# A change to a kernel

A Trainium2 kernel in Tile. Each change is traced through the code before it is run; then its result is given, and at the end why.

## The inputs

From the reference program:

~~~python
D_MODEL = 1024
BATCH = 1
SEQ = 512
DEPTH = 2
N_MIXERS = 2
N_LRU_LAYERS = (DEPTH + 1) // 2
N_FOX_LAYERS = DEPTH // 2
EPS = 1e-6
LRU_WIDTH = 1536
LRU_BLOCKS = 12
LRU_BLOCK_W = LRU_WIDTH // LRU_BLOCKS
CONV_WIDTH = 4
LRU_C = 8.0
FOX_HEADS = 16
FOX_HEAD_DIM = 64
FOX_WIDTH = FOX_HEADS * FOX_HEAD_DIM
Q_BLOCK = 128
NEG_INF = -1e30
D_CONV = D_MODEL
CONV_WIDTH_2 = 3
RET_HEADS = 4
RET_QK_DIM = 128
RET_V_DIM = 256
RET_QK = RET_HEADS * RET_QK_DIM
RET_V = RET_HEADS * RET_V_DIM
CHUNK = 128
ROPE_BASE = 10000.0
D_FF = 4 * D_MODEL
MAX_START = 1024
IN_SIZES = (D_CONV, D_CONV, D_CONV, RET_QK, RET_QK, RET_V, RET_V, D_MODEL, D_MODEL)
D_IN = 3 * D_CONV + 2 * RET_QK + 2 * RET_V + 2 * D_MODEL
_drawn_inputs = setup_inputs
def setup_inputs(seed=0):
    out = dict(first_inputs(seed))
    for name, value in second_inputs(seed + 1).items():
        if name != "x":
            out[name + "_2"] = value
    return out
def setup_inputs(seed=0):
    import zlib
    import numpy as np
    out = dict(_drawn_inputs(seed))
    spreads = {}
    factors = {'lru_ba': 8.0,
     'lru_bx': 8.0,
     'ret_norm_2': 7.135,
     'norm_final_2': 8.05,
     'norm_mlp_2': 3.457}
    for name, (base, spread) in spreads.items():
        noise = np.random.default_rng([zlib.crc32(name.encode()), seed]).standard_normal(out[name].shape)
        drawn = base * np.exp(spread * noise) if base else spread * noise
        out[name] = __import__('jax').numpy.asarray(drawn.astype(out[name].dtype))
    for name, factor in factors.items():
        out[name] = (out[name] * factor).astype(out[name].dtype)
    return out
~~~

## The kernel

This version passes the check below. Parts that the changes do not touch are left out, as marked.

~~~python
import math
from contextlib import ExitStack
import concourse.bass as bass
import concourse.tile as tile
from concourse import mybir
F32 = mybir.dt.float32
F32R = mybir.dt.float32r
BF16 = mybir.dt.bfloat16
I32 = mybir.dt.int32
AF = mybir.ActivationFunctionType
ALU = mybir.AluOpType
AX = mybir.AxisListType
P = 128
S = 512
D = 1024
KD = D // P
EPS = 1e-6
NEG = -1e30
LRU_W = 1536
LRU_B = 12
FOX_H = 16
RET_H = 4
FF = 4096
CONV_HALO = 3
PAIRS = (0, 4, 1, 5, 2, 6, 3, 7)
VEC = {}
# ... lines 27 to 38 left out
NVEC = _n
TR = 3
class Stream:
    def __init__(self, tc, raw, hi, lo, items, ahead):
        self.tc, self.nc, nc = tc, tc.nc, tc.nc
        self.nc, self.raw, self.hi, self.lo = nc, raw, hi, lo
        self.items, self.ahead = items, ahead
        self.done, self.taken = [], 0
        self.sums = self.sraw = None
    def _split(self, h, l, src):
        self.nc.scalar.copy(h, src)
        self.nc.vector.tensor_sub(l, src, h.bitcast(F32))
    def _emit_sums(self, i, s1, s2):
        nc, hw, nh = self.nc, KD * P, KD * P // 2
        pool = nc.gpsimd
        r1 = self.raw.tile([P, hw], F32, tag="wraw", name=f"wr{i}a")
        r2 = self.raw.tile([P, hw], F32, tag="wraw", name=f"wr{i}b")
# ... lines 56 to 59 left out
        def whole(names, src):
            h = self.hi.tile([P, hw], F32R, tag="whi", name=f"wh{i}{names[0]}")
            l = self.lo.tile([P, hw], F32R, tag="wlo", name=f"wl{i}{names[0]}")
            self._split(h, l, src)
            for n, nm in enumerate(names):
                c = slice(n * nh, (n + 1) * nh)
                out[nm] = tuple(t[:, c].rearrange("p (a b) -> p a b", b=P) for t in (h, l))
        def half(nm, src):
            h = self.sums.tile([P, nh], F32R, tag="shi", name=f"sh{i}{nm}")
            l = self.sums.tile([P, nh], F32R, tag="slo", name=f"sl{i}{nm}")
            self._split(h, l, src)
            out[nm] = tuple(t.rearrange("p (a b) -> p a b", b=P) for t in (h, l))
        def sraw(nm):
            return self.sraw.tile([P, nh], F32, tag="sraw", name=f"sr{i}{nm}")
# ... lines 74 to 86 left out
    def _emit(self):
# ... lines 88 to 93 left out
        r = self.raw.tile([P, KD * P], F32, tag="wraw", name=f"wr{i}")
        h = self.hi.tile([P, KD * P], F32R, tag="whi", name=f"wh{i}")
        l = self.lo.tile([P, KD * P], F32R, tag="wlo", name=f"wl{i}")
# ... lines 97 to 103 left out
    def prefetch(self, upto):
        while len(self.done) < min(len(self.items), upto):
            if self.items[len(self.done)][1] is None and self.sums is None:
                return
            self._emit()
    def next(self):
        ahead = 1 if self.items[self.taken][1] is None else self.ahead
        self.prefetch(self.taken + 1 + ahead)
        out = self.done[self.taken]
        self.done[self.taken] = None
        self.taken += 1
        return out
class Map:
    def __init__(self, **m):
        self.m = m
    def tile(self, shape, dtype, tag, name):
        pool, t = self.m[tag]
        return pool.tile(shape, dtype, tag=t, name=name)
def build(tc, A, out, dbg=None):
# ... lines 123 to 125 left out
    with ctx:
        ctx.enter_context(tc.manual_schedule(engines={mybir.EngineType.PE}))
        cst = ctx.enter_context(tc.tile_pool(name="cst", bufs=1))
        wraw = ctx.enter_context(tc.tile_pool(name="wraw", bufs=4))
        whi = ctx.enter_context(tc.tile_pool(name="whi", bufs=3))
        wlo = ctx.enter_context(tc.tile_pool(name="wlo", bufs=3))
        big = ctx.enter_context(tc.tile_pool(name="big", bufs=1))
        row = ctx.enter_context(tc.tile_pool(name="row", bufs=1))
        psp = ctx.enter_context(tc.tile_pool(name="psp", bufs=8, space=bass.MemoryType.PSUM))
        def psum(name):
            return psp.tile([P, S], F32, tag="ps", name=name)
        items = []
        def add(name, idx, a, b):
            items.append((A[name][idx], a, b))
# ... lines 140 to 145 left out
                add("lru_w_out", n - 7, 4, 256)
            if n > 1:
                add("lru_wab", n - 1, 2, P)
        add("lru_w_out", 4, 4, 256)
        add("lru_w_out", 5, 4, 256)
        add("lru_wab", LRU_B - 1, 2, P)
        for c in range(6, 12):
            add("lru_w_out", c, 4, 256)
        add("fox_f", 0, KD, 16)
        for p in range(8):
            for t in (0, 1, 3) if p else (0, 1):
                add("fox_w_in", t * 8 + p, KD, P)
            if p % 2 == 0:
                for kh in range(2):
                    add("fox_v", (p // 2) * 2 + kh, 4, 256)
            if p == 0:
                add("fox_w_in", 24, KD, P)
        for c in range(8):
            add("fox_w_out", c, 4, 256)
        for l in range(2):
            for h in range(RET_H):
                add(f"w_in{l}", 24 + h, KD, P)
                add(f"w_in{l}", 28 + h, KD, P)
                for kh in range(2):
                    add(f"w_v{l}", 2 * h + kh, 4, 256)
                add(f"w_in{l}", 40 + 2 * h, KD, P)
                add(f"w_in{l}", 41 + 2 * h, KD, P)
            for j in range(8):
                add(f"w_in{l}", 56 + j, KD, P)
            for j in range(8):
                add(f"w_ret_out{l}", j, KD, P)
            for j in range(8):
                for t in range(3):
                    add(f"w_in{l}", 8 * t + j, KD, P)
            add(f"w_in{l}", 48, KD, P)
            for j in range(8):
                if j < 7:
                    add(f"w_in{l}", 49 + j, KD, P)
                add(f"w_conv_out{l}", j, KD, P)
            for j in PAIRS:
                add(f"w_o{l}", j, KD, P)
            for g in range(4):
                for f in range(0, 8, 2):
                    items.append((A[f"w_up{l}"][8 * g + f], None, A[f"w_up{l}"][8 * g + f + 1]))
                for j in range(8):
                    add(f"w_down{l}", 8 * g + j, KD, P)
        W = Stream(tc, wraw, whi, wlo, items, 2)
        vec = cst.tile([P, NVEC], F32, name="vec")
        nc.sync.dma_start(vec, A["vec"])
        act.preload_act_table(AF.Exp)
        x = big.tile([P, KD, S], F32, name="x")
        nc.sync.dma_start(x[:, 0], A["xT"][:, 0])
        W.prefetch(1)
        for j in range(1, KD):
            nc.sync.dma_start(x[:, j], A["xT"][:, j])
        ident = cst.tile([P, P], F32, name="ident")
        nc.scalar.dma_start(ident, A["ident"])
        ones = cst.tile([P, P], F32R, name="ones")
        pool.memset(ones.bitcast(F32), 1.0)
        epsc = cst.tile([P, 1], F32, name="epsc")
        pool.memset(epsc, EPS)
        xH = big.tile([P, KD, S], F32R, name="xH")
        xL = big.tile([P, KD, S], F32R, name="xL")
        def v(name, j=0, w=1):
            o, n = VEC[name]
            return vec[:, o + j:o + j + w]
        def mm3(ps, wH, wL, aH, aL, start, stop):
            pe.matmul(ps, wH, aH, start=start, stop=False)
            pe.matmul(ps, wH, aL, start=False, stop=False)
            pe.matmul(ps, wL, aH, start=False, stop=stop)
        def proj(ps, wch, srcH=None, srcL=None, mid={}):
            h, l = wch
            srcH = xH if srcH is None else srcH
            srcL = xL if srcL is None else srcL
            for k in range(KD):
                mm3(ps, h[:, k], l[:, k], srcH[:, k], srcL[:, k], k == 0, k == KD - 1)
                if k in mid:
                    mid[k]()
            return ps
        def split(dH, dL, src):
            act.copy(dH, src)
            dve.tensor_sub(dL, src, dH.bitcast(F32))
        def rsqrt_row(dst, src, scale, tp, tag, load=True):
            shape = [P, src.shape[-1]]
            m = tp.tile(shape, F32, tag="rs_m", name=f"rsm_{tag}")
            t = tp.tile(shape, F32, tag="rs_t", name=f"rst_{tag}")
            if load:
                tc.keep_in_program_order(act.preload_act_table_set("natural_log_exp_and_others"))
            act.activation(t, src, AF.Ln, bias=epsc, scale=scale)
            dve.tensor_scalar(m, src, scale, EPS, ALU.mult, ALU.add)
            act.activation(dst, t, AF.Exp, scale=-0.5)
            dve.tensor_mul(t, dst, dst)
            dve.scalar_tensor_tensor(t, t, -0.5, m, ALU.mult, ALU.mult)
            dve.scalar_tensor_tensor(dst, t, 1.5, dst, ALU.add, ALU.mult)
        def colsum(acc, tp, tag):
            h = tp.tile([P, S], F32R, tag="cs_h", name=f"csh_{tag}")
            l = tp.tile([P, S], F32R, tag="cs_l", name=f"csl_{tag}")
            split(h, l, acc)
            ps = psum(f"cs_{tag}")
            pe.matmul(ps, ones, h, start=True, stop=False)
            pe.matmul(ps, ones, l, start=False, stop=True)
            return ps
        class Norm:
            def __init__(self, tag, tp, gain=None, gain2=None):
                self.tag, self.tp, self.gain, self.gain2 = tag, tp, gain, gain2
                self.cs = None
                self.acc = row.tile([P, S], F32, tag="nacc", name=f"nacc_{tag}")
                self.acc2 = row.tile([P, S], F32, tag="r2", name=f"nacc2_{tag}") if gain2 is not None else None
            def tile(self, j):
                if self.gain is not None:
                    g = self.gain[:, j:j + 1]
                    act.activation(xH[:, j], x[:, j], AF.Copy, scale=g)
                    dve.scalar_tensor_tensor(xL[:, j], x[:, j], g, xH[:, j].bitcast(F32), ALU.mult, ALU.subtract)
                for acc, scale in ((self.acc, 1.0), (self.acc2, self.gain2)):
                    if acc is None:
                        continue
                    sc = scale if isinstance(scale, float) else scale[:, j:j + 1]
                    if j == 0:
                        act.activation(acc, x[:, j], AF.Square, scale=sc)
                    else:
                        sq = self.tp.tile([P, S], F32, tag="nsq", name=f"nsq_{self.tag}_{j}")
                        act.activation(sq, x[:, j], AF.Square, scale=sc)
                        (dve if j > 5 and acc is self.acc2 else pool).tensor_add(acc, acc, sq)
            def sums(self, tp):
                self.cs = colsum(self.acc, tp, self.tag)
            def rows(self, tp):
                if self.cs is None:
                    self.sums(tp)
                r = row.tile([P, S], F32, tag="r", name=f"r_{self.tag}")
                rsqrt_row(r, self.cs, 1.0 / D, tp, self.tag)
                return r
        class PairNorm:
            def __init__(self, tag, tp, gain, TH, TL):
                self.n = Norm(tag, tp)
                self.gain, self.TH, self.TL, self.tp, self.tag = gain, TH, TL, tp, tag
                self.rows = self.n.rows
            def tile(self, j):
                self.n.tile(j)
                if j < 4:
                    S2 = S // 2
                    xa = self.xa = self.tp.tile([P, S], F32, tag="xga", name=f"xga_{self.tag}_{j}")
                    d = self.d = self.tp.tile([P, 4, S2], F32, tag="d", name=f"d_{self.tag}_{j}")
                    act.activation(xa, x[:, j], AF.Copy, scale=self.gain[:, j:j + 1])
                    split(xH[:, j, :S2], xL[:, j, :S2], xa[:, :S2])
                    dve.tensor_sub(d[:, 0], xa[:, S2:], xa[:, :S2])
                    return
                k, S2 = j - 4, S // 2
                xa, d = self.xa, self.d
                xb = self.tp.tile([P, S], F32, tag="xgb", name=f"xgb_{self.tag}_{k}")
                act.activation(xb, x[:, j], AF.Copy, scale=self.gain[:, j:j + 1])
                dve.tensor_sub(d[:, 1], xb[:, S2:], d[:, 0])
                split(self.TH[:, k, :2], self.TL[:, k, :2], d[:, :2])
                dve.tensor_sub(d[:, 2], xb[:, S2:], xa[:, S2:])
                dve.tensor_sub(d[:, 3], xb[:, :S2], d[:, 1])
                split(xH[:, j], xL[:, j], xb)
                split(self.TH[:, k, 2:], self.TL[:, k, 2:], d[:, 2:])
        def pair(tag, forms, cp, cs, first=False):
            w = W.next()
            S2 = S // 2
            ps = {}
            def prod(n, wn, xn, ks=range(4), stop=True):
                if n not in ps:
                    ps[n] = psum(f"{tag}_{n}")[:, :S2]
                h, l = w[wn]
                for k in ks:
                    bh, bl = forms[xn](k)
                    mm3(ps[n], h[:, k], l[:, k], bh, bl, k == 0, stop and k == 3)
            steps = ((1, "A11", "B11"), (2, "A12", "B21"), (5, "S1", "T1"), (6, "S2", "T2"))
            if first:
                for st in steps:
                    prod(*st, range(3), False)
                for st in steps:
                    prod(*st, range(3, 4))
            else:
                for st in steps:
                    prod(*st)
            s1 = cs.tile([P, S2], F32, tag="s1", name=f"s1_{tag}")
            s5 = cs.tile([P, S2], F32, tag="s5", name=f"s5_{tag}")
            z = cs.tile([P, S2], F32, tag="sz", name=f"sz_{tag}")
            c1 = cp.tile([P, S], F32, tag="c", name=f"c1_{tag}")
            c2 = cp.tile([P, S], F32, tag="c", name=f"c2_{tag}")
            act.copy(s1, ps[1])
            dve.tensor_add(c1[:, :S2], ps[2], s1)
            act.copy(s5, ps[5])
            dve.tensor_add(z, ps[6], s1)
            pool.tensor_add(s5, s5, z)
            prod(7, "S3", "T3")
            dve.tensor_add(z, ps[7], z)
            dve.tensor_add(c2[:, S2:], ps[7], s5)
            prod(3, "S4", "B22")
            dve.tensor_add(c1[:, S2:], ps[3], s5)
            prod(4, "A22", "T4")
            dve.tensor_add(c2[:, :S2], ps[4], z)
            return c1, c2
        def x_forms(TH, TL):
            S2 = S // 2
            f = {f"T{i + 1}": (lambda k, i=i: (TH[:, k, i], TL[:, k, i])) for i in range(4)}
            f["B11"] = lambda k: (xH[:, k, :S2], xL[:, k, :S2])
            f["B21"] = lambda k: (xH[:, 4 + k, :S2], xL[:, 4 + k, :S2])
            f["B22"] = lambda k: (xH[:, 4 + k, S2:], xL[:, 4 + k, S2:])
            return f
        def columns(r, tag):
            ps = psum(f"rc_{tag}")
            for b in range(4):
                pe.transpose(ps[:, b * P:(b + 1) * P], r[:, b * P:(b + 1) * P], ident)
            rc = row.tile([P, 4], F32, tag="rcol", name=f"rcol_{tag}")
            dve.tensor_copy(rc, ps.rearrange("p (b c) -> p b c", b=4)[:, :, 0])
            return rc
        def log1p_small(dst, e, tp, shape, tag):
            d = tp.tile(shape, F32, tag="lp_d", name=f"lpd_{tag}")
            s2 = tp.tile(shape, F32, tag="lp_s", name=f"lps_{tag}")
            dve.tensor_scalar(d, e, 2.0, None, ALU.add)
            dve.reciprocal(d, d)
            dve.tensor_mul(d, d, e)
            dve.tensor_mul(s2, d, d)
            dve.tensor_scalar(dst, s2, 1.0 / 15, None, ALU.mult)
            for c in (13, 11, 9, 7, 5, 3):
                dve.scalar_tensor_tensor(dst, dst, 1.0 / c, s2, ALU.add, ALU.mult)
            dve.scalar_tensor_tensor(dst, dst, 1.0, d, ALU.add, ALU.mult)
            dve.tensor_scalar(dst, dst, 2.0, None, ALU.mult)
        cosd = cst.tile([P, S], F32, name="cosd")
        sind = cst.tile([P, S], F32, name="sind")
        def trig():
# ... lines 369 to 380 left out
            MAGIC = 1.5 * 2 ** 23
            dve.tensor_scalar(kk, ang, 1.0 / tau, v("turn"), ALU.mult, ALU.add)
            dve.tensor_scalar(kk, kk, MAGIC, None, ALU.add)
            dve.tensor_scalar(kk, kk, MAGIC, None, ALU.subtract)
            for c in parts:
                    dve.scalar_tensor_tensor(ang, kk, -c, ang, ALU.mult, ALU.add)
# ... lines 387 to 392 left out
        with ExitStack() as lc:
            y1 = lc.enter_context(tc.tile_pool(name="l_y", bufs=8))
            t1 = lc.enter_context(tc.tile_pool(name="l_1", bufs=1))
            t2 = lc.enter_context(tc.tile_pool(name="l_2", bufs=2))
            t4 = lc.enter_context(tc.tile_pool(name="l_4", bufs=4))
            tn = Map(nsq=(t2, "sg"), cs_h=(t2, "xcH"), cs_l=(t2, "xcL"), rs_m=(t2, "a"), rs_t=(t2, "hs"))
            nrm = Norm("n0", tn, v("norm_g0", 0, 8))
            for j in range(KD):
                nrm.tile(j)
# ... lines 402 to 404 left out
            sp = cst.tile([P, 12], F32, name="sp")
            sp4 = cst.tile([P, 12], F32, name="sp4")
            sp8 = cst.tile([P, 12], F32, name="sp8")
            ap = v("lap", 0, 12)
            e = t1.tile([P, 12], F32, name="sp_e")
            dve.scalar_tensor_tensor(e, ap, -1.0, ap, ALU.mult, ALU.max)
            act.activation(e, e, AF.Exp, scale=-1.0)
            log1p_small(sp, e, t1, [P, 12], "sp")
            dve.tensor_scalar(e, ap, -1.0, 0.0, ALU.mult, ALU.max)
# ... lines 414 to 416 left out
            xbp = [t1.tile([P, CONV_HALO + S], F32, name=f"xbp{i}") for i in range(3)]
# ... lines 418 to 420 left out
            def lru_proj(n):
# ... lines 422 to 428 left out
                xc = t4.tile([P, S], F32, tag="xc", name=f"xc{n}")
# ... lines 430 to 432 left out
                xcH = t2.tile([P, S], F32R, tag="xcH", name=f"xcH{n}")
                xcL = t2.tile([P, S], F32R, tag="xcL", name=f"xcL{n}")
# ... lines 435 to 437 left out
                gt = t4.tile([P, S], F32, tag="gt", name=f"gt{n}")
# ... lines 439 to 441 left out
            def lru_gates(n):
                s = st[n]
                h, l = W.next()
                for i, nm in ((0, "psr"), (1, "psi")):
                    ps = psum(f"{nm}{n}")
                    mm3(ps, h[:, i], l[:, i], s["xcH"], s["xcL"], True, True)
                    s[nm] = ps
            def lru_tail(ns):
                for n in ns:
                    s = st[n]
                    rg = s["rg"] = t4.tile([P, S], F32, tag="rg", name=f"rg{n}")
                    ig = s["ig"] = t4.tile([P, S], F32, tag="ig", name=f"ig{n}")
                    sg = t2.tile([P, S], F32, tag="sg", name=f"sg{n}")
# ... lines 455 to 459 left out
                for n in ns:
                    s = st[n]
                    tau = s["tau"] = t4.tile([P, S], F32, tag="tau", name=f"tau{n}")
                    last = act.activation(tau, s["rg"], AF.Tanh, scale=sp4[:, n:n + 1]).ins
                for n in ns:
                    s = st[n]
                    with tc.issue_after(last):
                        exp = act.activation(s["rg"], s["rg"], AF.Exp, scale=sp8[:, n:n + 1]).ins
                    u, tau = s["rg"], s["tau"]
                    a = s["a"] = t2.tile([P, S], F32, tag="a", name=f"a{n}")
                    act.activation(u, u, AF.Copy, bias=0.5, scale=0.5)
                    dve.scalar_tensor_tensor(a, tau, -1.0, u, ALU.add, ALU.mult)
                    dve.scalar_tensor_tensor(u, a, 2.0, u, ALU.add, ALU.mult)
                    act.activation(a, u, AF.Copy, bias=-1.0, scale=2.0)
                for n in ns:
                    s = st[n]
                    s["sq"] = t2.tile([P, S], F32, tag="sg", name=f"sq{n}")
                    with tc.issue_after(exp):
                        act.activation(s["sq"], s["tau"], AF.Sqrt, scale=-1.0)
                for n in ns:
                    s = st[n]
                    b, hs = s["sq"], t2.tile([P, S], F32, tag="hs", name=f"hs{n}")
# ... lines 482 to 486 left out
                    yH[n] = y1.tile([P, S], F32R, tag="yH", name=f"yH{n}")
                    yL[n] = y1.tile([P, S], F32R, tag="yL", name=f"yL{n}")
# ... lines 489 to 491 left out
            def lru_out(g, cs, nx=None):
# ... lines 493 to 502 left out
                for c, ps in zip(cs, pss):
                    for i in range(2):
                        j = 2 * c + i
                        dve.tensor_add(x[:, j], ps[i], x[:, j])
                        if nx is not None:
                            nx.tile(j)
# ... lines 509 to 528 left out
        with ExitStack() as lc:
            t1 = lc.enter_context(tc.tile_pool(name="f_1", bufs=1))
            t2 = lc.enter_context(tc.tile_pool(name="f_2", bufs=2))
            t3 = lc.enter_context(tc.tile_pool(name="f_3", bufs=4))
            t8 = lc.enter_context(tc.tile_pool(name="f_8", bufs=8))
# ... lines 534 to 539 left out
            for k in range(KD):
                mm3(psf[:16], h[:, k], l[:, k], xH[:, k], xL[:, k], k == 0, k == KD - 1)
            psq = proj(psum("fq0"), W.next(), mid={1: lambda: nrm.sums(tn)})
            r = nrm.rows(tn)
            selc = t1.tile([P, FOX_H], F32, name="selc")
            nc.scalar.dma_start(selc, A["sel"])
            mraw = t3.tile([P, P], F32, tag="pr", name="mraw")
            nc.scalar.dma_start(mraw, A["mask"])
            mask = t1.tile([P, P], BF16, name="mask")
            dve.tensor_copy(mask, mraw)
            identb = t1.tile([P, P], BF16, name="identb")
            dve.tensor_copy(identb, ident)
            tri = t1.tile([P, S], F32R, tag="yo", name="tri")
            pool.dma_start(tri, A["tri"])
            f = t3.tile([16, S], F32, tag="pr", name="f")
            dve.tensor_mul(f, psf[:16], r[:16])
            fbias = dve.tensor_scalar(f, f, v("bf")[:16], None, ALU.add).ins
            def fox_forget():
# ... lines 558 to 560 left out
                ft, fa, fe = (t3.tile([P, 64], F32, tag="pr", name=n) for n in ("ft", "fa", "fe"))
                dve.tensor_copy(ft, pst[:, :64])
                dve.scalar_tensor_tensor(fe, ft, -1.0, ft, ALU.mult, ALU.max)
                act.activation(fe, fe, AF.Exp, scale=-1.0)
                log1p_small(fa, fe, tn, [P, 64], "ls")
                dve.scalar_tensor_tensor(ft, ft, 0.0, fa, ALU.min, ALU.subtract)
                fH = t3.tile([P, 64], F32R, tag="pr", name="fH")
                fL = t3.tile([P, 64], F32R, tag="pr", name="fL")
                split(fH, fL, ft)
                return fH, fL
            def fox_cum(fH, fL):
                psc = psum("cum")
                for i, (b, t) in enumerate([(b, fH) for b in range(4)] + [(b, fL) for b in (3, 2, 1, 0)]):
                    pe.matmul(psc[:16, b * P:], t[:, b * 16:(b + 1) * 16], tri[:, :S - b * P], start=i == 0, stop=i == 7)
                act.copy(ck[:16], psc[:16])
                dve.tensor_sub(ck[32:48], psc[:16], ck[:16].bitcast(F32))
            ck = t1.tile([P, S], F32R, name="ck")
            pool.memset(ck.bitcast(F32), 0.0)
            PTW = 3 * 384 + S
            PT = []
            for i in range(2):
                a = t1.tile([P, PTW], F32R, name=f"ptH{i}")
                b = t1.tile([P, PTW], F32R, name=f"ptL{i}")
# ... lines 584 to 588 left out
            def fox_v(c):
                vc = t1.tile([P, 4, 4, 2, 64], F32R, tag="vc", name=f"vc{c}")
                (h0, l0), (h1, l1) = W.next(), W.next()
                pss = []
                for tb in range(4):
                    ps = psum(f"v{c}_{tb}")[:, :256]
                    cs = slice(tb * P, (tb + 1) * P)
                    for k in range(KD):
                        h, l = (h0, l0) if k < 4 else (h1, l1)
                        mm3(ps, xH[:, k, cs], xL[:, k, cs], h[:, k % 4], l[:, k % 4], k == 0, k == KD - 1)
                    pss.append(ps)
                if c == 0:
                    fox_v.rc = columns(r, "n1")
                for tb, ps in enumerate(pss):
                    p4 = ps.rearrange("p (h d) -> p h d", h=4)
                    rc = fox_v.rc[:, tb:tb + 1]
                    act.activation(vc[:, tb, :, 0], p4, AF.Copy, scale=rc)
                    dve.scalar_tensor_tensor(vc[:, tb, :, 1], p4, rc, vc[:, tb, :, 0].bitcast(F32), ALU.mult, ALU.subtract)
                vt[c] = vc
            def fox_q(p):
                ps = proj(psum(f"fq{p}"), W.next()) if p else psq
                Tq = t2.tile([P, 2, S], F32R, tag="Tq", name=f"Tq{p}")
                qf = t3.tile([P, S], F32, tag="pr", name=f"qf{p}")
                dve.scalar_tensor_tensor(qf, ps, 0.125, r, ALU.mult, ALU.mult)
                act.copy(Tq[:64, 0], qf[:64])
                act.copy(Tq[64:, 1], qf[64:])
                dve.tensor_sub(Tq[64:, 0], qf[:64], Tq[:64, 0].bitcast(F32))
                dve.tensor_sub(Tq[:64, 1], qf[64:], Tq[64:, 1].bitcast(F32))
                qk[p] = [Tq]
            def fox_k(p):
                ps = proj(psum(f"fk{p}"), W.next())
                Kn = t1.tile([P, S], F32R, tag="Kn", name=f"Kn{p}")
                Tk = t1.tile([P, 2, S], F32R, tag="Tk", name=f"Tk{p}")
                kf = t3.tile([P, S], F32, tag="pr", name=f"kf{p}")
                dve.tensor_mul(kf, ps, r)
                act.copy(Kn, kf)
                act.copy(Tk[64:, 0], kf[:64])
                act.copy(Tk[:64, 1], kf[64:])
                dve.tensor_sub(Tk[:64, 0], kf[:64], Kn[:64].bitcast(F32))
                dve.tensor_sub(Tk[64:, 1], kf[64:], Kn[64:].bitcast(F32))
                qk[p] += [Kn, Tk]
            def fox_g(p, mid={}):
                ps = proj(psum(f"fgt{p}"), W.next(), mid=mid)
                sg = sgt[p] = t2.tile([P, S], F32, tag="sg", name=f"fsg{p}")
                dve.tensor_mul(sg, ps, r)
                act.activation(sg, sg, AF.Silu)
            def fox_sc(p, hh):
                Tq, Kn, Tk = qk[p]
                hd, b = 2 * p + hh, 64 * hh
                mxs = t2.tile([P, 8], F32, tag="mxs", name=f"mxs{hd}")
                sel = t2.tile([P, P], F32R, tag="sel", name=f"sel{hd}")
                pool.tensor_scalar(sel, ones.bitcast(F32), selc[:, hd:hd + 1], None, ALU.mult)
                for qb in range(4):
                    nk = (qb + 1) * P
                    N = max(256, nk)
                    qs = slice(qb * P, (qb + 1) * P)
                    ps = psum(f"sc{hd}_{qb}")
                    pe.matmul(ps[:, :N], Tq[b:b + 64, hh, qs], Kn[b:b + 64, :N], start=True, stop=False)
                    pe.matmul(ps[:, :N], Tq[:, hh, qs], Tk[:, hh, :N], start=False, stop=False)
                    pe.matmul(ps[:, :N], sel, ck[:, :N], start=False, stop=False)
                    pe.matmul(ps[:, qs], identb, mask, start=False, stop=True)
                    mx, sm = mxs[:, qb:qb + 1], mxs[:, 4 + qb:5 + qb]
                    dve.tensor_reduce(mx, ps[:, :nk], AX.X, ALU.max, negate=True)
                    pr = t2.tile([P, nk], F32, tag=f"pr{qb}", name=f"pr{hd}_{qb}")
                    act.activation(pr, ps[:, :nk], AF.Exp, bias=mx, accum_out=sm)
                    dve.reciprocal(sm, sm)
                    dve.tensor_scalar(pr, pr, sm, None, ALU.mult)
                    prs[hd, qb] = pr
            def fox_tr(p, hh):
                hd = 2 * p + hh
                pH, pL = PT[hh]
                for qb in range(4):
                    pr = prs.pop((hd, qb))
                    pt = psum(f"pt{hd}_{qb}")
                    for kb in range(qb + 1):
                        pe.transpose(pt[:, kb * P:(kb + 1) * P], pr[:, kb * P:(kb + 1) * P], ident)
                    n = qb + 1
                    src = pt[:, :n * P].rearrange("p (b q) -> p b q", b=n)
                    if n == 4:
                        dsts = [t[:, P:P + 1536].rearrange("p (b q) -> p b q", b=4)[:, :, 256:] for t in (pH, pL)]
                    else:
                        dsts = [t[:, :1536].rearrange("p (b q) -> p b q", b=4)[:, :n, qb * P:(qb + 1) * P] for t in (pH, pL)]
                    act.copy(dsts[0], src)
                    dve.tensor_sub(dsts[1], src, dsts[0].bitcast(F32))
            def fox_pv(p, hh):
                hd, b = 2 * p + hh, 64 * hh
                pH, pL = PT[hh]
                if hh == 0:
                    yot[p] = t1.tile([P, S], F32, tag="yo", name=f"yo{p}")
                yo = yot[p]
                po = psum(f"po{hd}")
                vc, vi = vt[p // 2], hd % 4
                order = [(kb, pH) for kb in range(4)] + [(kb, pL) for kb in (3, 2, 1, 0)]
                for i, (kb, pt) in enumerate(order):
                    q0 = Q0[kb]
                    pe.matmul(po[:, q0:], vc[:, kb, vi].rearrange("p a d -> p (a d)"), pt[:, 384 * kb + q0:384 * kb + S], start=i == 0, stop=i == 7)
                act.copy(yo[b:b + 64], po[64:])
                dve.tensor_add(yo[b:b + 64], po[:64], yo[b:b + 64])
                if hh == 1:
                    pool.tensor_mul(yo, yo, sgt[p])
                    yH[p] = t8.tile([P, S], F32R, tag="yH", name=f"fyH{p}")
                    yL[p] = t8.tile([P, S], F32R, tag="yL", name=f"fyL{p}")
                    split(yH[p], yL[p], yo)
            def fox_out(g, c, nx=None):
                h, l = W.next()
                pss = [psum(f"fo{g}_{2 * c + i}") for i in range(2)]
                for ks in (range(3), range(3, 4)):
                    for i in range(2):
                        for k in ks:
                            n = 4 * g + k
                            mm3(pss[i], h[:, k, i * P:(i + 1) * P], l[:, k, i * P:(i + 1) * P], yH[n], yL[n], k == 0, k == 3)
                for i in range(2):
                    j, ps = 2 * c + i, pss[i]
                    dve.tensor_add(x[:, j], ps, x[:, j])
                    if nx is not None:
                        nx.tile(j)
            fox_q(0)
            fox_k(0)
            fhl = fox_forget()
            with tc.issue_after(fbias):
                trig()
            fox_v(0)
            fox_g(0, {5: lambda: fox_cum(*fhl)})
            for p in range(1, 8):
                fox_sc(p - 1, 0)
                fox_q(p)
                fox_sc(p - 1, 1)
                fox_tr(p - 1, 0)
                fox_k(p)
                fox_tr(p - 1, 1)
                fox_pv(p - 1, 0)
                fox_g(p)
                fox_pv(p - 1, 1)
                if p % 2 == 0:
                    fox_v(p // 2)
            fox_sc(7, 0)
            fox_out(0, 0)
            fox_sc(7, 1)
            fox_tr(7, 0)
            fox_out(0, 1)
            fox_tr(7, 1)
            fox_pv(7, 0)
            fox_out(0, 2)
            fox_pv(7, 1)
            fox_out(0, 3)
            gb0 = cst.tile([P, 8], F32, name="gb0")
            dve.tensor_mul(gb0, v("final_g", 0, 8), v("nmix0", 0, 8))
            nrm = Norm("nf", tn, gb0, v("final_g", 0, 8))
            for c in range(4):
                fox_out(1, c, nrm)
            if dbg:
                for j in range(KD):
                    nc.sync.dma_start(dbg["x2"][:, j], x[:, j])
        def finish(ah, nrm, tp):
            S2, JS = S // 2, (5, 6, 7)
            ws = [W.next() for _ in JS]
            onesf = ones.bitcast(F32)
            for j in range(3, 5):
                act.activation(x[:, j], x[:, j], AF.Copy, scale=v("nfin", j))
            sums = {}
            def down(b, j, mid):
                h, l = ws[j - JS[0]]
                hs = slice(b * S2, (b + 1) * S2)
                ps = psum(f"dl{j}_{b}")[:, :S2]
                for k in range(8):
                    mm3(ps, h[:, k], l[:, k], ah[k][0][:, hs], ah[k][1][:, hs], k == 0, k == 7)
                    if k in mid:
                        mid[k]()
                dve.tensor_add(x[:, j, hs], ps, x[:, j, hs])
                sq = tp.tile([P, S2], F32, tag="c", name=f"lsq{j}_{b}")
                act.activation(sq, x[:, j, hs], AF.Square)
                if j == 7:
                    sums[b, 1] = sq
                else:
                    pool.tensor_add(nrm.acc[:, hs], nrm.acc[:, hs], sq)
            def sum_start(b):
                sums[b, 0] = psum(f"ls{b}")[:, :S2]
                pe.matmul(sums[b, 0], onesf, nrm.acc[:, b * S2:(b + 1) * S2], start=True, stop=False)
            def sum_end(b):
                pe.matmul(sums[b, 0], onesf, sums[b, 1], start=False, stop=True)
            def norm(b):
                hs = slice(b * S2, (b + 1) * S2)
                r = row.tile([P, S], F32, tag="r2", name=f"lr{b}")[:, :S2]
                rsqrt_row(r, sums[b, 0], 1.0 / D, Map(rs_m=(tp, "c"), rs_t=(tp, "c")), f"l{b}", b == 0)
                os = [wraw.tile([P, KD * P], F32, tag="wraw", name=f"o{b}_{i}") for i in range(2)]
                for i, j in enumerate((3, 0, 1, 2, 4, 5, 6, 7)):
                    o = os[j // 4][:, j % 4 * S2:j % 4 * S2 + S2]
                    if j in (3, 4):
                        pool.tensor_mul(o, x[:, j, hs], r)
                    else:
                        dve.scalar_tensor_tensor(o, x[:, j, hs], v("nfin", j), r, ALU.mult, ALU.mult)
                for i in range(2):
                    for c in range(0, 4, 2):
                        (nc.sync if c else nc.scalar).dma_start(
                            out[:, 4 * i + c:4 * i + c + 2, hs],
                            os[i][:, c * S2:(c + 2) * S2].rearrange("p (a b) -> p a b", a=2),
                        )
            none = {}
            down(0, 5, none)
            down(0, 6, none)
            down(0, 7, none)
            down(1, 5, {3: lambda: (sum_start(0), sum_end(0), norm(0))})
            down(1, 6, none)
            down(1, 7, none)
            sum_start(1)
            sum_end(1)
            norm(1)
        for li in range(2):
            last = li == 1
            lay = ExitStack()
            gbt = lay.enter_context(tc.tile_pool(name=f"s{li}_g", bufs=1, side="right")).tile([P, KD, S], F32, name=f"gbt{li}")
            with ExitStack() as lc:
                t1 = lc.enter_context(tc.tile_pool(name=f"s{li}_1", bufs=1))
                t2 = lc.enter_context(tc.tile_pool(name=f"s{li}_2", bufs=2))
                bg = lc.enter_context(tc.tile_pool(name=f"s{li}_b", bufs=1))
                cosr = t1.tile([P, S], F32, name="cosr")
                sinr = t1.tile([P, S], F32, name="sinr")
                yrH = bg.tile([P, KD, S], F32R, tag="b1h", name=f"yrH{li}")
                yrL = bg.tile([P, KD, S], F32R, tag="b1l", name=f"yrL{li}")
                tn = Map(cs_h=(t1, "cs_h"), cs_l=(t1, "cs_l"), rs_m=(t1, "gacc"), rs_t=(t1, "gsq"))
                SO = (0, 512, 896, 1152)
                def rot(nm, h, ps):
                    a = t2.tile([P, S], F32, tag="ra", name=f"ra{nm}{li}_{h}")
                    b = t1.tile([P, S], F32, tag="rb", name=f"rb{nm}{li}_{h}")
                    dve.tensor_mul(a, ps, cosr)
                    dve.tensor_mul(b[:64], ps[64:], sinr[64:])
                    dve.tensor_mul(b[64:], ps[:64], sinr[:64])
                    pool.tensor_add(a, a, b)
                    H = t1.tile([P, S], F32R, tag=f"{nm}H", name=f"{nm}H{li}_{h}")
                    L = t1.tile([P, S], F32R, tag=f"{nm}L", name=f"{nm}L{li}_{h}")
                    split(H, L, a)
                    return H, L
                def first_rows():
                    if li:
                        r = nrm.rows(tn)
                    else:
                        r0 = nrm.rows(tn)
                        s2 = t1.tile([P, S], F32, tag="rstd", name="s2n")
                        ps = colsum(nrm.acc2, tn, "n2")
                        dve.tensor_mul(s2, ps, r0)
                        dve.tensor_mul(s2, s2, r0)
                        r = row.tile([P, S], F32, tag="r2", name="r_b")
                        rsqrt_row(r, s2, 1.0 / D, tn, "n2")
                        dve.tensor_mul(r, r, r0)
                    dve.tensor_mul(cosr, cosd, r)
                    dve.tensor_mul(sinr, sind, r)
                    return r, (None if li else r0)
                def head_o(h, VH, VL, sH, sL, gs):
                    po = [psum(f"ro{li}_{h}_{i}") for i in range(2)]
                    for i in range(2):
                        vs = slice(i * P, (i + 1) * P)
                        order = [(kb, VH, sH) for kb in range(4)]
                        for kb in (3, 2, 1, 0):
                            order += [(kb, VL, sH), (kb, VH, sL)]
                        for n, (kb, vp, sp_) in enumerate(order):
                            q0 = min(kb * P, 256)
                            so = slice(SO[kb], SO[kb] + S - q0)
                            pe.matmul(po[i][:, q0:], vp[:, kb, vs], sp_[:, so], start=n == 0, stop=n == 11)
                    acc = t1.tile([P, S], F32, tag="gacc", name=f"gacc{li}_{h}")
                    sq = t1.tile([P, S], F32, tag="gsq", name=f"gsq{li}_{h}")
# ... lines 849 to 854 left out
                def head_norm(h, acc, gs):
                    rs = t1.tile([P, S], F32, tag="rstd", name=f"rstd{li}_{h}")
                    rsqrt_row(rs, colsum(acc, tn, f"g{li}_{h}"), 1.0 / 256, tn, f"g{li}_{h}")
                    for i in range(2):
                        g = gs[i]
                        dve.tensor_mul(g, g, rs)
                        split(yrH[:, 2 * h + i], yrL[:, 2 * h + i], g)
                prev = None
                for h in range(RET_H):
                    dk = t1.tile([P, P + S], F32, tag="dk", name=f"dk{li}_{h}")
# ... lines 865 to 876 left out
                    for tb in range(4):
                        ps = psum(f"rv{li}_{h}_{tb}")[:, :256]
                        cs = slice(tb * P, (tb + 1) * P)
                        for k in range(KD):
                            wh, wl = (h0, l0) if k < 4 else (h1, l1)
                            mm3(ps, xH[:, k, cs], xL[:, k, cs], wh[:, k % 4], wl[:, k % 4], k == 0, k == KD - 1)
                        pss.append(ps)
                    psg = []
# ... lines 885 to 888 left out
                    VH = t1.tile([P, 4, 256], F32R, tag="VH", name=f"VH{li}_{h}")
                    VL = t1.tile([P, 4, 256], F32R, tag="VL", name=f"VL{li}_{h}")
                    for tb, ps in enumerate(pss):
                        vv = t2.tile([P, 256], F32, tag="vv", name=f"vv{li}_{h}_{tb}")
                        mu = t2.tile([P, 1], F32, tag="mu", name=f"mu{li}_{h}_{tb}")
                        act.activation(vv, ps, AF.Copy, scale=rc[:, tb:tb + 1], accum_out=mu)
                        pool.tensor_scalar(mu, mu, -1.0 / 256, None, ALU.mult)
                        act.activation(VH[:, tb], vv, AF.Identity, bias=mu)
                        dve.scalar_tensor_tensor(VL[:, tb], vv, mu, VH[:, tb].bitcast(F32), ALU.add, ALU.subtract)
                    if prev:
                        head_norm(*prev)
                    gs = []
                    for i in range(2):
                        ps = psg[i] if psg else proj(psum(f"rg{li}_{h}_{i}"), W.next())
                        g = t2.tile([P, S], F32, tag=f"sg{i}", name=f"rsg{li}_{h}_{i}")
# ... lines 904 to 906 left out
                    sH = t1.tile([P, 1408], F32R, tag="sH", name=f"sH{li}_{h}")
                    sL = t1.tile([P, 1408], F32R, tag="sL", name=f"sL{li}_{h}")
                    for kb in range(4):
# ... lines 910 to 917 left out
                        dve.tensor_mul(sf[:, :n], ps, dk[:, d0:d0 + n])
                        split(sH[:, so], sL[:, so], sf[:, :n])
                    prev = (h, VH, VL, sH, sL, gs)
                for j in range(8):
# ... lines 922 to 936 left out
            zp_ = zt.enter_context(tc.tile_pool(name=f"z{li}", bufs=1))
            with ExitStack() as lc:
                t1 = lc.enter_context(tc.tile_pool(name=f"c{li}_1", bufs=1))
                t2 = lc.enter_context(tc.tile_pool(name=f"c{li}_2", bufs=2))
                rr = t1.tile([P, S], F32, name="rr")
                pool.tensor_mul(rr, r, r)
                zH = zp_.tile([P, KD, S], F32R, tag="zH", name=f"zH{li}")
                zL = zp_.tile([P, KD, S], F32R, tag="zL", name=f"zL{li}")
                zp = [t1.tile([P, 2 + S], F32, name=f"zp{i}") for i in range(2)]
                for t in zp:
                    pool.memset(t[:, :2], 0.0)
                for j in range(8):
                    pb = proj(psum(f"cb{li}_{j}"), W.next())
                    cb = t2.tile([P, S], F32, tag="cb", name=f"cb{li}_{j}")
                    dve.tensor_mul(cb, pb, r)
                    pc = proj(psum(f"cc{li}_{j}"), W.next())
                    cc = t2.tile([P, S], F32, tag="cc", name=f"cc{li}_{j}")
# ... lines 954 to 960 left out
                    pool.tensor_mul(cc, cc, cb)
                    split(zH[:, j], zL[:, j], cc)
                mH = t1.tile([P, KD, S], F32R, name=f"mH{li}")
                mL = t1.tile([P, KD, S], F32R, name=f"mL{li}")
                def gate_a(j):
                    ps = proj(psum(f"ga{li}_{j}"), W.next())
                    ga = t2.tile([P, S], F32, tag="cb", name=f"ga{li}_{j}")
                    dve.tensor_mul(ga, ps, r)
                    act.activation(ga, ga, AF.Sigmoid)
                    return ga
                ga = gate_a(0)
                for j in range(8):
# ... lines 973 to 975 left out
                    dve.tensor_add(ga, ga, gbt[:, j])
                    split(mH[:, j], mL[:, j], ga)
                    ga = nxt
                TH = zp_.tile([P, 4, 4, S // 2], F32R, tag="zH", name=f"TH{li}")
                TL = zp_.tile([P, 4, 4, S // 2], F32R, tag="zL", name=f"TL{li}")
# ... lines 981 to 985 left out
                W.sums = lay.enter_context(tc.tile_pool(name=f"u{li}_s", bufs=3, side="right"))
                W.sraw = lay.enter_context(tc.tile_pool(name=f"u{li}_r", bufs=2, side="right"))
                for j in PAIRS:
                    ps = proj(psum(f"wo{li}_{j}"), W.next(), mH, mL)
                    dve.tensor_add(x[:, j], ps, x[:, j])
                    nrm.tile(j)
            with ExitStack() as lc:
                t1 = lc.enter_context(tc.tile_pool(name=f"u{li}_1", bufs=1))
                t2 = lc.enter_context(tc.tile_pool(name=f"u{li}_2", bufs=2))
                t4 = lc.enter_context(tc.tile_pool(name=f"u{li}_4", bufs=4))
                ta = lc.enter_context(tc.tile_pool(name=f"u{li}_a", bufs=8))
                forms = x_forms(TH, TL)
                tn = Map(cs_h=(ta, "aH"), cs_l=(ta, "aL"), rs_m=(t4, "c"), rs_t=(t4, "c"), nsq=(t4, "c"))
                for g in range(4):
                    ah = []
                    for f in range(0, 8, 2):
# ... lines 1002 to 1005 left out
                        for i in range(2):
# ... lines 1007 to 1009 left out
                            aH = ta.tile([P, S], F32R, tag="aH", name=f"aH{li}_{g}_{f + i}")
                            aL = ta.tile([P, S], F32R, tag="aL", name=f"aL{li}_{g}_{f + i}")
                            split(aH, aL, t)
                            ah.append((aH, aL))
                    head = [(W.next(), psum(f"dn{li}_{g}_{j}")) for j in range(2)]
# ... lines 1015 to 1018 left out
                    for j in range(5 if last and g == 3 else 8):
# ... lines 1020 to 1027 left out
                        if g == 3:
                            nrm.tile(j)
# ... lines 1030 to 1037 left out
def lay_out(inputs):
    import numpy as np
    f32 = np.float32
    A = {}
    x = np.asarray(inputs["x"])
    A["xT"] = np.ascontiguousarray(x[0].T.reshape(KD, P, S).transpose(1, 0, 2))
    def rel(w, kt, c):
        w = np.asarray(w)
        k, n = w.shape
        t = w.reshape(k // (P * kt), kt, P, n // c, c).transpose(0, 3, 2, 1, 4)
        return np.ascontiguousarray(t.reshape(-1, P, kt * c))
# ... lines 1049 to 1066 left out
    def put(name, a):
        o, n = VEC[name]
        vec[:, o:o + n] = np.asarray(a).reshape(n, P).T
# ... lines 1070 to 1107 left out
def kernel(**inputs):
# ... lines 1109 to 1112 left out
    A = lay_out(inputs)
    aps = {
        n: nc.dram_tensor(f"in_{n}", a.shape, mybir.dt.from_np(a.dtype), kind="ExternalInput").ap()
        for n, a in A.items()
    }
    out = nc.dram_tensor("out_0", (P, KD, S), F32, kind="ExternalOutput").ap()
# ... lines 1119 to 1124 left out
~~~

## The check

Each version is built for the chip and then run in the instruction-level simulator with its race detector on. The run must end, and the outputs must be finite and agree with the reference within bounds. A version can fail by a data race, a semaphore race, a deadlock, NaN or inf, wrong values, a read of memory that it has not written, or a refusal by the build. The simulator fills memory that was never written with NaN and refuses most reads of bytes that still belong to an earlier tile. Tile gives a tile its slot at its first write; tiles of one tag take their slots in the order in which the code first writes them, while other ready work may be reordered; a deadlock over slots is found when the kernel is built.

## Change 1, to the kernel above

~~~diff
--- before.py
+++ after.py
@@ -734,7 +734,7 @@
             gb0 = cst.tile([P, 8], F32, name="gb0")
             dve.tensor_mul(gb0, v("final_g", 0, 8), v("nmix0", 0, 8))
             nrm = Norm("nf", tn, gb0, v("final_g", 0, 8))
-            for c in range(4):
+            for c in range(0, 4, 2):
                 fox_out(1, c, nrm)
             if dbg:
                 for j in range(KD):
~~~

### Trace

1. The only hunk changes `for c in range(4):` to `for c in range(0, 4, 2):` around `fox_out(1, c, nrm)`. It touches:
   - the number of `W.next()` calls;
   - the PSUM tiles `fo1_{2c+i}` (tag "ps", 8 slots);
   - the `x[:, j]` updates;
   - the `nrm.tile(j)` calls, which write `xH`, `xL`, `nacc` and `r2`.

   No shape, pool or tag is edited.

2. Trips of the loop by hand.
   - Before, c = 0, 1, 2, 3 gave j = 0,1 / 2,3 / 4,5 / 6,7, with one `h, l = W.next()` each.
   - After, the first trip is c = 0 with j = 0, 1. The second and last is c = 2 with j = 4, 5.
   - There is no middle trip. Tiles j = 2, 3, 6, 7 never receive the second half (heads n = 4..7) of the fox output.

3. Does the skip leave something unwritten?
   - `nrm.tile(j)` writes `xH[:, j]` and `xL[:, j]`. For j = 2, 3, 6, 7 these are not rewritten here. `xH` and `xL` are single tiles of pool `big`, though, and the fox projections already read all eight k of them (`xH[:, k]` for `k in range(KD)` with `psf`). The bytes are therefore old normalised values of the same tile, not unwritten memory.
   - `nacc` and `r2` start at j = 0 with `act.activation(acc, x[:, j], AF.Square, scale=sc)`, which still runs, so they are initialised. They sum four of the eight tiles.
   - The numbers would be wrong but finite, and no uninitialised read shows here.

4. PSUM and slots. Each trip allocates two "ps" tiles and drains both by `dve.tensor_add(x[:, j], ps, x[:, j])`. Fewer trips only lower the demand. The question whether the skipped trips strand a slot closes here: no PSUM tile is created for them.

5. The weight stream. `fox_w_out` is queued by `for c in range(8): add("fox_w_out", c, 4, 256)`.
   - The four calls `fox_out(0, 0..3)` take chunks 0 to 3.
   - Trip c = 0 takes chunk 4. Trip c = 2 takes chunk 5, because `next()` returns `self.done[self.taken]` in list order whatever c is. Chunk 5 holds the columns for j = 2, 3, so it is also applied to the wrong j = 4, 5.
   - Chunks 6 and 7 stay in the list, and `self.taken` is two behind from here on. `next()` has no name check that would realign it.

6. Who takes chunks 6 and 7? The following items are `w_in0` 24+h, `w_in0` 28+h, two `w_v0` with (4, 256), then two more `w_in0`. The consumers at the top of the head loop lie in the left-out lines 865 to 876. The queue order and `rot(nm, h, ps)` indicate q and k projections before the (h0, l0), (h1, l1) pair. If so, the q projection receives chunk 6.

7. Shapes in that call. `_emit` is partly left out, but its view is fixed by use: `fox_out` reads `h[:, k, i * P:(i + 1) * P]` with k below 4 and i up to 1, so a (4, 256) item is [128, 4, 256].
   - `proj` loops `for k in range(KD)` and issues `mm3(ps, h[:, k], l[:, k], ...)`.
   - At k = 0 the stationary operand is `h[:, 0]`, [128, 256], whereas the output `ps` has 128 partitions. The Trainium skill puts the stationary operand at 128×128, so 256 columns is not a legal operand.
   - At k = 4 the index would also pass the end of a dimension of size 4.

8. Does this depend on the left-out order? The printed v loop gives an independent check. `mm3(ps, xH[:, k, cs], xL[:, k, cs], wh[:, k % 4], ...)` writes `ps` sliced to `[:, :256]`. With the stream two behind, (h0, l0) would be `w_in0` 24, viewed [128, 8, 128]. The moving operand would then have 128 columns against an output of 256. Under any order, two (4, 256) chunks sit ahead of a sequence whose kinds change, and the consumers' kinds no longer match.

9. Deadlock over `whi`/`wlo` (3 slots)? An unread chunk is not kept waiting for a reader that never comes. In any case the wrongly shaped operand is met while layer 0 is being traced, before any scheduling.

10. Weighing. The wrong sums of steps 2, 3 and 5 are certain but would only show in a run. The shifted stream hands a 256-column weight to a projection that needs 128 columns, and this is met while the instructions are being built. The forecast is that the build refuses the kernel on an operand shape or index in the first retention layer. Wrong values would follow only if the builder accepted the operand.

Verdict before the run: the build refuses it (chance of passing: 1 in 100).

### Result

The version was refused by the build.

~~~text
AssertionError: matmul output partition dimension mismatch: expected 256 (lhsT free dimension), but got 128
  line 1120, in kernel: build(tc, aps, out)
  line 866, in build: ps = proj(psum(f"rq{li}_{h}"), W.next())
  line 221, in proj: mm3(ps, h[:, k], l[:, k], srcH[:, k], srcL[:, k], k == 0, k == KD - 1)
  line 213, in mm3: pe.matmul(ps, wH, aH, start=start, stop=False)
~~~

## Why change 1 failed

Another version passed the same check. Against the failing version:

~~~diff
--- before.py
+++ after.py
@@ -251,11 +251,15 @@
                 self.cs = None
                 self.acc = row.tile([P, S], F32, tag="nacc", name=f"nacc_{tag}")
                 self.acc2 = row.tile([P, S], F32, tag="r2", name=f"nacc2_{tag}") if gain2 is not None else None
+            def split(self, j):
+                g = self.gain[:, j:j + 1]
+                act.activation(xH[:, j], x[:, j], AF.Copy, scale=g)
+                dve.scalar_tensor_tensor(xL[:, j], x[:, j], g, xH[:, j].bitcast(F32), ALU.mult, ALU.subtract)
             def tile(self, j):
                 if self.gain is not None:
-                    g = self.gain[:, j:j + 1]
-                    act.activation(xH[:, j], x[:, j], AF.Copy, scale=g)
-                    dve.scalar_tensor_tensor(xL[:, j], x[:, j], g, xH[:, j].bitcast(F32), ALU.mult, ALU.subtract)
+                    self.split(j)
+                self.square(j)
+            def square(self, j):
                 for acc, scale in ((self.acc, 1.0), (self.acc2, self.gain2)):
                     if acc is None:
                         continue
@@ -734,7 +738,7 @@
             gb0 = cst.tile([P, 8], F32, name="gb0")
             dve.tensor_mul(gb0, v("final_g", 0, 8), v("nmix0", 0, 8))
             nrm = Norm("nf", tn, gb0, v("final_g", 0, 8))
-            for c in range(0, 4, 2):
+            for c in range(4):
                 fox_out(1, c, nrm)
             if dbg:
                 for j in range(KD):
~~~

The edited loop `for c in range(0, 4, 2):` calls `fox_out(1, c, nrm)` twice instead of four times, and each call takes exactly one stream item through `h, l = W.next()`. The list still queues eight items with `for c in range(8): add("fox_w_out", c, 4, 256)`. The four `fox_out(0, …)` calls take chunks 0 to 3 and the two remaining calls take chunks 4 and 5. Chunks 6 and 7 stay in the queue.

`next()` returns `self.done[self.taken]` by position, so the next consumer, `proj(psum(f"rq{li}_{h}"), W.next())`, gets chunk 6. That item is viewed as 4 blocks of 256 columns. At k = 0 `mm3` passes `h[:, 0]`, 128 by 256, as the stationary operand, while the output tile has 128 partitions. The builder's check is that the output's partition count equals lhsT's free dimension: 256 expected, 128 found. The rule comes from the message and agrees with the skill's `lhsT.T @ rhs`.

In the repair, `for c in range(4):` restores the two missing takes and also the two missing output pairs, so it cures the cause and does not merely silence the check.

On a chip. The build refuses this version, so no program exists and nothing reaches a chip.

The trace in hindsight. Steps 5 to 7 decided it: 4 + 2 takes against 8 queued items, then a 256-column weight in a 128-column projection.

Step 2 has one false phrase, "(heads n = 4..7)": n in `fox_out` indexes `yH[n]`, one per pair of heads, so n = 4 to 7 is heads 8 to 15. Step 3 has another, "old normalised values": `Norm.tile` writes `x[:, j]` times the gain into `xH` and `xL`, and the row factor `r` is multiplied in after the projection, as in `dve.tensor_mul(f, psf[:16], r[:16])`. The bytes are old gain-scaled values; they are written all the same, so the step's conclusion stands.

Step 6 rested on left-out lines for the consumer order; the message's `rq` call settles it. The view of the item in step 7 rested on partly omitted `_emit` and is confirmed by the 256. The wrong values of steps 2, 3 and 5 were not run; the passing version takes all four trips and does not have them. The index past 4 blocks at k = 4 was not reached.

To carry over. When a change alters the trip count of a loop that takes items from a positional queue, count the takes against the items queued, and match the shape of the next leftover item with the next consumer.
